# A change to a kernel

A Trainium2 kernel in Tile for eight cores. Each change is traced through the code before it is run; then its result is given, and at the end why.

## The reference

~~~python
import jax, jax.numpy as jnp
from jax import lax
import numpy as np
D_MODEL = 2048
BATCH = 1
SEQ = 512
DEPTH = 1
CONV_GROUPS = 8
CONV_WIDTH = D_MODEL // 2
CONV_K = 3
SGU_GROUPS = 8
SGU_WIDTH = D_MODEL // 2
SGU_GROUP_DIM = SGU_WIDTH // SGU_GROUPS
CHUNK = 128
N_BRANCH = 2
BRANCH_WIDTH = CONV_WIDTH
D_IN = 3 * CONV_WIDTH + 2 * SGU_WIDTH + N_BRANCH * D_MODEL
N_EXPERT_GROUPS = 4
EXPERTS_PER_GROUP = 8
N_EXPERTS = N_EXPERT_GROUPS * EXPERTS_PER_GROUP
TOP_K = 2
D_EXPERT = D_MODEL // 4
MOE_BLOCK = 128
EPS = 1e-6
kernel_name = "hybrid_conv_sgu_hmoe_block"
def rmsnorm(x, g):
    xf = x.astype(jnp.float32)
    y = xf * lax.rsqrt(jnp.mean(xf * xf, axis=-1, keepdims=True) + EPS)
    return (y * g.astype(jnp.float32)).astype(x.dtype)
def layernorm(x, g, b):
    xf = x.astype(jnp.float32)
    mu = jnp.mean(xf, axis=-1, keepdims=True)
    xc = xf - mu
    var = jnp.mean(xc * xc, axis=-1, keepdims=True)
    y = xc * lax.rsqrt(var + EPS)
    return (y * g.astype(jnp.float32) + b.astype(jnp.float32)).astype(x.dtype)
def hybrid_mixer(xn, w_in, b_gate, conv_w, ln_v_g, ln_v_b, sgu_w, sgu_b, w_branch, w_out):
    bsz, s, _ = xn.shape
    proj = xn @ w_in
    c_pre, b_post, xa, z, gates = jnp.split(
        proj, [CONV_WIDTH, 2 * CONV_WIDTH, 3 * CONV_WIDTH, 3 * CONV_WIDTH + 2 * SGU_WIDTH], axis=-1)
    xc = c_pre * xa
    xp = jnp.pad(xc, ((0, 0), (CONV_K - 1, 0), (0, 0)))
    conv = conv_w[0] * xp[:, 0:s]
    for k in range(1, CONV_K):
        conv = conv + conv_w[k] * xp[:, k:k + s]
    y_a = b_post * conv
    z = jax.nn.gelu(z)
    u, v = jnp.split(z, 2, axis=-1)
    v = layernorm(v, ln_v_g, ln_v_b)
    v = v.reshape(bsz, s // CHUNK, CHUNK, SGU_GROUPS, SGU_GROUP_DIM)
    causal = jnp.tril(jnp.ones((CHUNK, CHUNK), dtype=bool))
    ws = jnp.where(causal[None], sgu_w, jnp.zeros_like(sgu_w))
    mixed = jnp.einsum('gts,bnsgc->bntgc', ws, v) + sgu_b.T[:, :, None]
    y_b = u * mixed.reshape(bsz, s, SGU_WIDTH)
    branches = jnp.stack([y_a, y_b], axis=2)
    br = jnp.einsum('bsrw,rwd->bsrd', branches, w_branch)
    g = jax.nn.sigmoid(gates + b_gate).reshape(bsz, s, N_BRANCH, D_MODEL)
    merged = jnp.sum(g * br, axis=2)
    return merged @ w_out
def hier_moe(xn, router_g, router_g_b, router_e, router_e_b, w_gate, w_up, w_down):
    bsz, s, d = xn.shape
    n = bsz * s
    xt = xn.reshape(n, d)
    g_logits = (xt @ router_g + router_g_b).astype(jnp.float32)
    g_prob = jax.nn.softmax(g_logits, axis=-1)
    g_idx = jnp.argmax(g_logits, axis=-1)
    g_w = jnp.take_along_axis(g_prob, g_idx[:, None], axis=1)[:, 0]
    e_logits = (xt @ router_e + router_e_b).astype(jnp.float32).reshape(n, N_EXPERT_GROUPS, EXPERTS_PER_GROUP)
    e_sel = jnp.take_along_axis(e_logits, g_idx[:, None, None], axis=1)[:, 0]
    e_prob = jax.nn.softmax(e_sel, axis=-1)
    top_w, top_i = lax.top_k(e_prob, TOP_K)
    top_w = top_w / jnp.sum(top_w, axis=-1, keepdims=True)
    expert_id = (g_idx[:, None] * EXPERTS_PER_GROUP + top_i).astype(jnp.int32)
    weight = (g_w[:, None] * top_w).astype(xt.dtype)
    a = n * TOP_K
    flat_e = expert_id.reshape(a)
    flat_tok = jnp.repeat(jnp.arange(n, dtype=jnp.int32), TOP_K)
    flat_w = weight.reshape(a)
    order = jnp.argsort(flat_e)
    sorted_e = flat_e[order]
    counts = jnp.bincount(flat_e, length=N_EXPERTS).astype(jnp.int32)
    start = jnp.cumsum(counts) - counts
    padded = (counts + MOE_BLOCK - 1) // MOE_BLOCK * MOE_BLOCK
    pad_end = jnp.cumsum(padded)
    pad_start = pad_end - padded
    rank = jnp.arange(a, dtype=jnp.int32) - start[sorted_e]
    dest = pad_start[sorted_e] + rank
    p = -(-a // MOE_BLOCK) * MOE_BLOCK + N_EXPERTS * MOE_BLOCK
    buf_tok = jnp.zeros((p,), jnp.int32).at[dest].set(flat_tok[order])
    buf_w = jnp.zeros((p,), xt.dtype).at[dest].set(flat_w[order])
    n_blocks = p // MOE_BLOCK
    block_e = jnp.minimum(
        jnp.searchsorted(pad_end, jnp.arange(n_blocks, dtype=jnp.int32) * MOE_BLOCK, side='right'),
        N_EXPERTS - 1)
    xb = xt[buf_tok].reshape(n_blocks, MOE_BLOCK, d)
    def expert_block(args):
        xblk, e = args
        h = jax.nn.silu(xblk @ w_gate[e]) * (xblk @ w_up[e])
        return h @ w_down[e]
    yb = lax.map(expert_block, (xb, block_e))
    y = jax.ops.segment_sum(yb.reshape(p, d) * buf_w[:, None], buf_tok, num_segments=n)
    return y.reshape(bsz, s, d)
def setup_float32(seed: int = 0) -> dict:
    key = jax.random.key(0)
    ks = jax.random.split(key, 24)
    def nrm(k, shape, scale):
        return jax.random.normal(k, shape, jnp.float32) * scale
    d = D_MODEL
    return {
        "x": nrm(ks[0], (BATCH, SEQ, d), 1.0),
        "norm1_g": 1.0 + nrm(ks[1], (DEPTH, d), 0.02),
        "w_in": nrm(ks[2], (DEPTH, d, D_IN), d ** -0.5),
        "b_gate": nrm(ks[3], (DEPTH, N_BRANCH * d), 0.02),
        "conv_w": nrm(ks[4], (DEPTH, CONV_K, CONV_WIDTH), CONV_K ** -0.5),
        "ln_v_g": 1.0 + nrm(ks[5], (DEPTH, SGU_WIDTH), 0.02),
        "ln_v_b": nrm(ks[6], (DEPTH, SGU_WIDTH), 0.02),
        "sgu_w": nrm(ks[7], (DEPTH, SGU_GROUPS, CHUNK, CHUNK), CHUNK ** -0.5),
        "sgu_b": 1.0 + nrm(ks[8], (DEPTH, SGU_GROUPS, CHUNK), 0.02),
        "w_branch": nrm(ks[9], (DEPTH, N_BRANCH, BRANCH_WIDTH, d), BRANCH_WIDTH ** -0.5),
        "w_out": nrm(ks[10], (DEPTH, d, d), d ** -0.5),
        "norm2_g": 1.0 + nrm(ks[11], (DEPTH, d), 0.02),
        "router_g": nrm(ks[12], (DEPTH, d, N_EXPERT_GROUPS), d ** -0.5),
        "router_g_b": nrm(ks[13], (DEPTH, N_EXPERT_GROUPS), 0.01),
        "router_e": nrm(ks[14], (DEPTH, d, N_EXPERTS), d ** -0.5),
        "router_e_b": nrm(ks[15], (DEPTH, N_EXPERTS), 0.01),
        "w_gate": nrm(ks[16], (DEPTH, N_EXPERTS, d, D_EXPERT), d ** -0.5),
        "w_up": nrm(ks[17], (DEPTH, N_EXPERTS, d, D_EXPERT), d ** -0.5),
        "w_down": nrm(ks[18], (DEPTH, N_EXPERTS, D_EXPERT, d), D_EXPERT ** -0.5),
        "final_g": 1.0 + nrm(ks[19], (d,), 0.02),
    }
def reference_float32(x, norm1_g, w_in, b_gate, conv_w, ln_v_g, ln_v_b, sgu_w, sgu_b, w_branch, w_out,
              norm2_g, router_g, router_g_b, router_e, router_e_b, w_gate, w_up, w_down, final_g):
    h = x
    for l in range(DEPTH):
        h = h + hybrid_mixer(rmsnorm(h, norm1_g[l]), w_in[l], b_gate[l], conv_w[l], ln_v_g[l], ln_v_b[l],
                             sgu_w[l], sgu_b[l], w_branch[l], w_out[l])
        h = h + hier_moe(rmsnorm(h, norm2_g[l]), router_g[l], router_g_b[l], router_e[l], router_e_b[l],
                         w_gate[l], w_up[l], w_down[l])
    return rmsnorm(h, final_g)
_drawn_inputs = setup_float32
def setup_float32(seed=0):
    import zlib
    import numpy as np
    out = dict(_drawn_inputs(seed))
    spreads = {}
    factors = {'b_gate': 3.573,
     'ln_v_g': 18.981,
     'ln_v_b': 21.524,
     'sgu_b': 14.431,
     'router_g_b': 17.749,
     'router_e_b': 22.021,
     'final_g': 8.479,
     'norm2_g': 4.738}
    for name, (base, spread) in spreads.items():
        noise = np.random.default_rng([zlib.crc32(name.encode()), seed]).standard_normal(out[name].shape)
        drawn = base * np.exp(spread * noise) if base else spread * noise
        out[name] = __import__('jax').numpy.asarray(drawn.astype(out[name].dtype))
    for name, factor in factors.items():
        out[name] = (out[name] * factor).astype(out[name].dtype)
    return out
def setup_inputs():
    return {k: jnp.asarray(v).astype(jnp.bfloat16) for k, v in setup_float32(0).items()}
def reference(**inputs):
    out = reference_float32(**{k: v.astype(jnp.float32) for k, v in inputs.items()})
    return jax.tree.map(lambda v: v.astype(jnp.bfloat16), out)
~~~

## The kernel

This version passes the check below.

~~~python
import concourse.bass as bass
from concourse import mybir
from concourse.masks import make_identity
F32 = mybir.dt.float32
BF = mybir.dt.bfloat16
F16 = mybir.dt.float16
I32 = mybir.dt.int32
U32 = mybir.dt.uint32
AF = mybir.ActivationFunctionType
OP = mybir.AluOpType
AX = mybir.AxisListType
G = [list(range(8))]
KB = 1024
EPS = 1e-6
SC = 2.0 ** -6
ALL = ("core_a", "core_b", "hbm")
def input_shard_spec():
    return {
        "w_gate": (None, ALL, None, None),
        "w_up": (None, ALL, None, None),
        "w_down": (None, ALL, None, None),
        "w_branch": (None, None, None, ALL),
        "w_out": (None, None, ALL),
        "sgu_w": (None, ALL, None, None),
        "sgu_b": (None, ALL, None),
        "ln_v_g": (None, ALL),
        "ln_v_b": (None, ALL),
        "conv_w": (None, None, ALL),
    }
def kernel(tc, ins, outs):
    nc = tc.nc
    pid = nc.partition_id()
    V, S, T, P = nc.vector, nc.scalar, nc.tensor, nc.gpsimd
    ybuf = nc.dram_tensor("ybuf", [4, 8, 4, 128, 256], BF)
    loads = []
    def load(out, in_, depth=3, eng=None):
        d = (eng or nc.sync).dma_start(out=out, in_=in_)
        if depth and len(loads) >= depth:
            tc.add_manual_dep(
                d.ins, loads[-depth].ins.name,
                mybir.DependencyInfo(mybir.DependencyClass.Sync, mybir.DependencyReason.DATA),
                reason="bound the loads in flight")
        if depth:
            loads.append(d)
        return d
    win = ins["w_in"].rearrange("o (k p) n -> p (o k) n", p=128)
    with tc.sbuf_pool(name="big", bufs=1) as big, tc.sbuf_pool(name="cst", bufs=1) as cst, tc.psum_pool(name="psum", bufs=1) as pp:
        banks = [pp.tile([128, 512], F32, name="bank%d" % i) for i in range(8)]
        turn = {"ps": 0, "pst": 0}
        def ps():
            turn["ps"] += 1
            return banks[turn["ps"] % 6]
        def pst(dt):
            turn["pst"] += 1
            return banks[6 + turn["pst"] % 2][:, 0:256].bitcast(dt)
        def bt(name, shape, dt, off):
            return big.tile(shape, dt, name=name, offset=off)
        x_tok = bt("x_tok", [128, 4, 2048], BF, 0)
        y_all = bt("y_all", [128, 8, 2, 512], F16, 48 * KB)
        xnT = bt("xnT", [128, 16, 512], F16, 96 * KB)
        m_all = bt("m_all", [128, 8, 2, 512], F16, 112 * KB)
        hTok = bt("hTok", [128, 8, 4, 256], BF, 160 * KB)
        def ct(name, shape, dt):
            return cst.tile(shape, dt, name=name)
        st_all = ct("st_all", [128, 8, 24], F32)
        lg_all = ct("lg_all", [128, 8, 148], F32)
        id32 = ct("id32", [128, 128], F32)
        id16 = ct("id16", [128, 128], F16)
        rows = ct("rows", [40, 128], BF)
        cols = ct("cols", [128, 40], F32)
        lng = ct("lng", [128, 128], BF)
        lnb = ct("lnb", [128, 128], BF)
        g2bc = ct("g2bc", [128, 256], BF)
        fgbc = ct("fgbc", [128, 256], BF)
        rbias = ct("rbias", [128, 36], BF)
        rt = ct("rt", [128, 2, 36], BF)
        xmine = ct("xmine", [128, 4, 256], BF)
        wst = ct("wst", [128, 128], BF)
        wsT = ct("wsT", [128, 128], BF)
        sgb = ct("sgb", [1, 128], BF)
        ones_r = ct("ones_r", [1, 128], F16)
        ones_b = ct("ones_b", [128, 128], BF)
        tri = ct("tri", [128, 128], BF)
        iota128 = ct("iota128", [128, 128], F32)
        iota32 = ct("iota32", [128, 32], F32)
        dsc = ct("dsc", [128, 4], F32)
        h = ct("h", [128, 4, 256], F32)
        prt = ct("prt", [128, 148], F32)
        xr = ins["x"].rearrange("o (t p) d -> p (o t) d", p=128)
        A = nc.scalar
        V.memset(rows[:], 0.0)
        A.dma_start(out=rows[0:16, :], in_=ins["norm1_g"].rearrange("o (k p) -> (o k) p", p=128))
        offs = {"v": 4096, "u": 3072, "c": 0, "a": 2048, "b": 1024}
        wins = {n: bt("win_%s" % n, [128, 16, 128], BF, (16 + 4 * i) * KB) for i, n in enumerate("vucab")}
        for c in range(4):
            load(x_tok[:, :, c * 512:(c + 1) * 512], xr[:, :, c * 512:(c + 1) * 512], depth=0)
            load(wins["v"][:, c * 4:(c + 1) * 4, :], win[:, c * 4:(c + 1) * 4, bass.ds(pid * 128 + 4096, 128)], depth=0)
        for n in "ucab":
            load(wins[n][:], win[:, :, bass.ds(pid * 128 + offs[n], 128)])
        for r in range(2):
            A.dma_start(out=rows[32 + 2 * r:34 + 2 * r, :],
                        in_=ins["b_gate"][0:1, bass.ds(pid * 256 + 2048 * r, 256)].rearrange("o (k p) -> (o k) p", p=128))
        A.dma_start(out=rows[36:39, :], in_=ins["conv_w"].rearrange("o k p -> (o k) p"))
        P.dma_start(out=wst[:], in_=ins["sgu_w"].rearrange("o g t s -> t (o g s)"))
        P.dma_start(out=sgb[:], in_=ins["sgu_b"].rearrange("o g t -> o (g t)"))
        P.dma_start(out=lng[:], in_=ins["ln_v_g"].broadcast_to([128, 128]))
        P.dma_start(out=lnb[:], in_=ins["ln_v_b"].broadcast_to([128, 128]))
        gw = []
        for r in range(2):
            w = bt("wing%d" % r, [128, 16, 256], BF, (64 + 8 * r) * KB)
            load(w[:], win[:, :, bass.ds(pid * 256 + 5120 + 2048 * r, 256)])
            gw.append(w)
        w_br = bt("w_br", [128, 16, 256], BF, 80 * KB)
        load(w_br[:], ins["w_branch"].rearrange("o r (k p) n -> p (o r k) n", p=128))
        w_out = bt("w_out", [128, 16, 256], BF, 128 * KB)
        load(w_out[:], ins["w_out"].rearrange("o (k p) n -> p (o k) n", p=128))
        P.dma_start(out=xmine[:], in_=xr[:, :, bass.ds(pid * 256, 256)])
        P.dma_start(out=g2bc[:], in_=ins["norm2_g"][0:1, bass.ds(pid * 256, 256)].broadcast_to([128, 256]))
        P.dma_start(out=fgbc[:], in_=ins["final_g"].rearrange("(o d) -> o d", o=1)[0:1, bass.ds(pid * 256, 256)].broadcast_to([128, 256]))
        P.dma_start(out=rbias[:, 0:4], in_=ins["router_g_b"][0:1, :].broadcast_to([128, 4]))
        P.dma_start(out=rbias[:, 4:36], in_=ins["router_e_b"][0:1, :].broadcast_to([128, 32]))
        P.dma_start(out=rt[:, :, 0:4], in_=ins["router_g"][0, bass.ds(pid * 256, 256), :].rearrange("(k p) n -> p k n", p=128))
        P.dma_start(out=rt[:, :, 4:36], in_=ins["router_e"][0, bass.ds(pid * 256, 256), :].rearrange("(k p) n -> p k n", p=128))
        make_identity(nc, id32[:])
        V.tensor_copy(out=id16[:], in_=id32[:])
        V.memset(ones_r[:], 1.0)
        V.memset(ones_b[:], 1.0)
        P.affine_select(out=tri[:], in_=ones_b[:], pattern=[[1, 128]], compare_op=OP.is_gt, fill=0.0, base=0, channel_multiplier=-1)
        P.iota(iota128[:], pattern=[[1, 128]], base=0, channel_multiplier=0, allow_small_or_imprecise_dtypes=True)
        P.iota(iota32[:], pattern=[[1, 32]], base=0, channel_multiplier=0, allow_small_or_imprecise_dtypes=True)
        P.iota(dsc[:], pattern=[[-1, 4]], base=4, channel_multiplier=0, allow_small_or_imprecise_dtypes=True)
        nhalf = ct("nhalf", [128, 4], F32)
        V.memset(nhalf[:], -0.5)
        dsc8 = ct("dsc8", [128, 8], F32)
        P.iota(dsc8[:], pattern=[[-1, 8]], base=8, channel_multiplier=0, allow_small_or_imprecise_dtypes=True)
        with tc.collective(replica_groups=G, shared_outs=[st_all[:], y_all[:], m_all[:], lg_all[:], hTok[:]], sems=10) as cc:
            with tc.sbuf_pool(name="mix", bufs=1) as mx:
                def mt(name, shape, dt, bufs=1):
                    return mx.tile(shape, dt, name=name, tag=name, bufs=bufs)
                idb = mt("idb", [128, 128], BF)
                V.tensor_copy(out=idb[:], in_=id32[:])
                def small_cols(r0, r1):
                    pt = pst(BF)
                    T.transpose(pt[:, 0:r1 - r0], rows[r0:r1, :], idb[r0:r1, r0:r1])
                    V.tensor_copy(out=cols[:, r0:r1], in_=pt[:, 0:r1 - r0])
                small_cols(0, 16)
                junk = bt("junk", [128, 512], BF, 144 * KB)
                ssc = mt("ssc", [128, 4, 4], F32)
                ss = mt("ss", [128, 4], F32)
                pv = ps()
                for c in range(4):
                    for k in range(4 * c, 4 * c + 4):
                        p = pst(BF)
                        for t in range(4):
                            T.transpose(p[:, t * 128:(t + 1) * 128], x_tok[:, t, k * 128:(k + 1) * 128], idb[:])
                        if k % 4 == 3:
                            S.activation(out=xnT[:, k, :], in_=p[:], func=AF.Copy, scale=cols[:, k:k + 1])
                        else:
                            V.tensor_scalar(xnT[:, k, :], p[:], cols[:, k:k + 1], None, op0=OP.mult)
                        T.matmul(pv[:], lhsT=wins["v"][:, k, :], rhs=xnT[:, k, :], start=(k == 0), stop=(k == 15))
                    for t in range(4):
                        S.activation(out=junk[:], in_=x_tok[:, t, c * 512:(c + 1) * 512], func=AF.Square, accum_out=ssc[:, t, c:c + 1])
                V.tensor_reduce(out=ss[:], in_=ssc[:], axis=AX.X, op=OP.add)
                V.tensor_scalar(ss[:], ss[:], 1.0 / 2048, EPS, op0=OP.mult, op1=OP.add)
                P.tensor_tensor(out=ss[:], in0=ss[:], in1=nhalf[:], op=OP.pow)
                diag = bt("diag", [128, 4, 128], F32, 144 * KB)
                ones32 = bt("ones32", [128, 128], F32, 146 * KB)
                V.memset(ones32[:], 1.0)
                for t in range(4):
                    V.tensor_scalar(diag[:, t, :], id32[:], ss[:, t:t + 1], None, op0=OP.mult)
                prb = ps()
                T.matmul(prb[:], lhsT=ones32[:], rhs=diag[:].rearrange("p a b -> p (a b)"), start=True, stop=True)
                rbc = mt("rbc", [128, 512], F32)
                rbc2 = bt("rbc2", [128, 512], F32, 148 * KB)
                V.tensor_copy(out=rbc[:], in_=prb[:])
                V.tensor_tensor(out=rbc2[:], in0=rbc[:], in1=rbc[:], op=OP.mult)
                small_cols(32, 39)
                pt = pst(BF)
                T.transpose(pt[:, 0:128], wst[:], idb[:])
                V.tensor_copy(out=wst[:], in_=pt[:, 0:128])
                P.affine_select(out=wsT[:], in_=wst[:], pattern=[[1, 128]], compare_op=OP.is_ge, fill=0.0, base=0, channel_multiplier=-1)
                def proj(w, c0=0):
                    p = ps()
                    for k in range(16):
                        T.matmul(p[:], lhsT=w[:, k, c0:c0 + 128], rhs=xnT[:, k, :], start=(k == 0), stop=(k == 15))
                    return p
                gs = {}
                def gate(d, r):
                    pg = proj(gw[r], d * 128)
                    g = bt("g%d%d" % (d, r), [128, 512], F16, (88 + 2 * d + r) * KB)
                    tg = mt("tg", [128, 512], F32, 2)
                    V.tensor_tensor(out=tg[:], in0=pg[:], in1=rbc[:], op=OP.mult)
                    S.activation(out=g[:], in_=tg[:], func=AF.Sigmoid, bias=cols[:, 32 + 2 * r + d:33 + 2 * r + d])
                    gs[d, r] = g
                gv = mt("tg", [128, 512], F32, 2)
                V.tensor_tensor(out=gv[:], in0=pv[:], in1=rbc[:], op=OP.mult)
                S.activation(out=gv[:], in_=gv[:], func=AF.Gelu_apprx_tanh)
                pu = proj(wins["u"])
                gu = mt("gu", [128, 512], F32)
                V.tensor_tensor(out=gu[:], in0=pu[:], in1=rbc[:], op=OP.mult)
                S.activation(out=gu[:], in_=gu[:], func=AF.Gelu_apprx_tanh)
                pvt = ps()
                for t in range(4):
                    T.transpose(pvt[:, t * 128:(t + 1) * 128], gv[:, t * 128:(t + 1) * 128], id32[:])
                vt = mt("vt", [128, 4, 128], F32)
                V.tensor_copy(out=vt[:].rearrange("p a b -> p (a b)"), in_=pvt[:])
                st = mt("st", [128, 4, 6], F32)
                for t in range(4):
                    V.bn_stats(out=st[:, t, :], in_=vt[:, t, :])
                cc.remote_dma_broadcast_einops(st_all[:], st[:].rearrange("p a b -> p (a b)"), remote_sem=cc.sems[0], repeat="R p f -> S p R f")
                cc.wait_inc(cc.sems[0], 16, acquire=[st_all[:]])
                y = mt("y", [128, 2, 512], F16)
                def send_y(r):
                    cc.remote_dma_broadcast_einops(y_all[:, :, r, :], y[:, r, :], remote_sem=cc.sems[1 + r], repeat="R p f -> S p R f")
                    cc.wait_inc(cc.sems[1 + r], 16, acquire=[y_all[:, :, r, :]])
                pc = proj(wins["c"])
                cpre = bt("cpre", [128, 512], F32, 152 * KB)
                V.tensor_tensor(out=cpre[:], in0=pc[:], in1=rbc2[:], op=OP.mult)
                pxa = proj(wins["a"])
                xc = mt("xc", [128, 514], F32)
                V.memset(xc[:, 0:2], 0.0)
                V.tensor_tensor(out=xc[:, 2:514], in0=pxa[:], in1=cpre[:], op=OP.mult)
                pb = proj(wins["b"])
                cv = bt("cv", [128, 512], F32, 150 * KB)
                V.tensor_scalar(cv[:], xc[:, 0:512], cols[:, 36:37], None, op0=OP.mult)
                V.scalar_tensor_tensor(cv[:], xc[:, 1:513], cols[:, 37:38], cv[:], op0=OP.mult, op1=OP.add)
                V.scalar_tensor_tensor(cv[:], xc[:, 2:514], cols[:, 38:39], cv[:], op0=OP.mult, op1=OP.add)
                V.tensor_tensor(out=cv[:], in0=cv[:], in1=rbc[:], op=OP.mult)
                mv = mt("mv", [128, 4, 2], F32)
                vh = bt("vh", [128, 4, 128], F16, 154 * KB)
                sta = st_all[:].rearrange("p r (t s) -> p r t s", s=6)
                for t in range(4):
                    V.bn_aggr(out=mv[:, t, :], in_=sta[:, :, t, :])
                V.tensor_scalar(mv[:, :, 1], mv[:, :, 1], EPS, None, op0=OP.add)
                P.tensor_tensor(out=mv[:, :, 1], in0=mv[:, :, 1], in1=nhalf[:], op=OP.pow)
                for t in range(4):
                    V.tensor_scalar(vt[:, t, :], vt[:, t, :], mv[:, t, 0:1], mv[:, t, 1:2], op0=OP.subtract, op1=OP.mult)
                V.tensor_tensor(out=vt[:], in0=vt[:], in1=lng[:].unsqueeze(1).broadcast_to([128, 4, 128]), op=OP.mult)
                V.tensor_tensor(out=vh[:], in0=vt[:], in1=lnb[:].unsqueeze(1).broadcast_to([128, 4, 128]), op=OP.add)
                V.scalar_tensor_tensor(y[:, 0, :], pb[:], SC, cv[:], op0=OP.mult, op1=OP.mult)
                send_y(0)
                pm = ps()
                for t in range(4):
                    T.matmul(pm[:, t * 128:(t + 1) * 128], lhsT=vh[:, t, :], rhs=wsT[:], start=True, stop=False)
                    T.matmul(pm[:, t * 128:(t + 1) * 128], lhsT=ones_r[:], rhs=sgb[:], start=False, stop=True)
                V.scalar_tensor_tensor(y[:, 1, :], pm[:], SC, gu[:], op0=OP.mult, op1=OP.mult)
                send_y(1)
                for d in range(2):
                    for r in range(2):
                        gate(d, r)
                m = bt("m", [128, 2, 512], F16, 136 * KB)
                for d in range(2):
                    tmp = []
                    for r in range(2):
                        pbr = ps()
                        for k in range(8):
                            T.matmul(pbr[:], lhsT=w_br[:, r * 8 + k, d * 128:(d + 1) * 128], rhs=y_all[:, k, r, :], start=(k == 0), stop=(k == 7))
                        tt = bt("br%d" % r, [128, 512], F32, (138 + 2 * r) * KB)
                        V.tensor_tensor(out=tt[:], in0=pbr[:], in1=gs[d, r][:], op=OP.mult)
                        tmp.append(tt)
                    V.tensor_tensor(out=m[:, d, :], in0=tmp[0][:], in1=tmp[1][:], op=OP.add)
                    cc.remote_dma_broadcast_einops(m_all[:, :, d, :], m[:, d, :], remote_sem=cc.sems[3 + d], repeat="R p f -> S p R f")
                    cc.wait_inc(cc.sems[3 + d], 16, acquire=[m_all[:, :, d, :]])
                hg = bt("hg", [128, 4, 256], F16, 152 * KB)
                hb = bt("hb", [128, 4, 256], BF, 154 * KB)
                hgT = bt("hgT", [128, 2, 512], F16, 156 * KB)
                jh = bt("jh", [128, 256], BF, 158 * KB)
                V.tensor_scalar(xmine[:], xmine[:], SC, None, op0=OP.mult)
                pl = ps()
                phs = [ps() for t in range(4)]
                for d in range(2):
                    for t in range(4):
                        for r in range(8):
                            T.matmul(phs[t][:, 0:256], lhsT=m_all[:, r, d, t * 128:(t + 1) * 128], rhs=w_out[:, 2 * r + d, :], start=(d + r == 0), stop=(d + r == 8))
                for t in range(4):
                    ph = phs[t]
                    V.tensor_tensor(out=h[:, t, :], in0=ph[:, 0:256], in1=xmine[:, t, :], op=OP.add)
                    V.tensor_tensor(out=hg[:, t, :], in0=h[:, t, :], in1=g2bc[:], op=OP.mult)
                    S.activation(out=jh[:], in_=h[:, t, :], func=AF.Square, accum_out=prt[:, 144 + t:145 + t])
                    pt = pst(F16)
                    for d in range(2):
                        T.transpose(pt[:, d * 128:(d + 1) * 128], hg[:, t, d * 128:(d + 1) * 128], id16[:])
                    S.copy(out=hgT[:, :, t * 128:(t + 1) * 128], in_=pt[:, 0:256].rearrange("p (d c) -> p d c", d=2))
                    V.tensor_copy(out=hb[:, t, :], in_=hg[:, t, :])
                    for d in range(2):
                        T.matmul(pl[:, t * 36:(t + 1) * 36], lhsT=hgT[:, d, t * 128:(t + 1) * 128], rhs=rt[:, d, :], start=(d == 0), stop=(d == 1))
                    if t == 3:
                        V.tensor_copy(out=prt[:, 0:144], in_=pl[:, 0:144])
                        cc.remote_dma_broadcast_einops(lg_all[:], prt[:], remote_sem=cc.sems[5], repeat="R p f -> S p R f")
                        cc.wait_inc(cc.sems[5], 16, acquire=[lg_all[:]])
                    cc.remote_dma_broadcast_einops(hTok[:, :, t, :], hb[:, t, :], remote_sem=cc.sems[6 + t], repeat="R p f -> S p R f")
                    cc.wait_inc(cc.sems[6 + t], 16, acquire=[hTok[:, :, t, :]])
        wg, wu, wd = [], [], []
        for e in range(4):
            o = 48 * KB * (e % 3)
            a = bt("wg%d" % e, [128, 16, 512], BF, o)
            b = bt("wu%d" % e, [128, 16, 512], BF, o + 16 * KB)
            c = bt("wd%d" % e, [128, 4, 2048], BF, o + 32 * KB)
            for w, n in ((a, "w_gate"), (b, "w_up")):
                src = ins[n][0, e].rearrange("(k p) n -> p k n", p=128)
                for q in range(4):
                    load(w[:, q * 4:(q + 1) * 4, :], src[:, q * 4:(q + 1) * 4, :])
            src = ins["w_down"][0, e].rearrange("(k p) n -> p k n", p=128)
            for q in range(4):
                load(c[:, q:q + 1, :], src[:, q:q + 1, :])
            wg.append(a), wu.append(b), wd.append(c)
        fin = bt("fin", [128, 8, 1024], BF, 48 * KB)
        ssf = ct("ssf", [128, 8, 4], F32)
        with tc.collective(replica_groups=G, shared_outs=[ybuf[:], fin[:], ssf[:]], sems=6) as cc, \
                tc.sbuf_pool(name="moe", bufs=1) as mo:
            def mt(name, shape, dt, bufs=1):
                return mo.tile(shape, dt, name=name, tag=name, bufs=bufs)
            if True:
                lg = mt("lg", [128, 148], F32)
                V.tensor_reduce(out=lg[:], in_=lg_all[:].rearrange("p r f -> p f r"), axis=AX.X, op=OP.add)
                rstd = mt("rstd", [128, 4], F32)
                V.tensor_scalar(rstd[:], lg[:, 144:148], 1.0 / 2048, EPS * SC * SC, op0=OP.mult, op1=OP.add)
                P.tensor_tensor(out=rstd[:], in0=rstd[:], in1=nhalf[:], op=OP.pow)
                L = mt("L", [128, 4, 36], F32)
                V.tensor_tensor(out=L[:], in0=lg[:, 0:144].rearrange("p (t n) -> p t n", n=36), in1=rstd[:].unsqueeze(2).broadcast_to([128, 4, 36]), op=OP.mult)
                V.tensor_tensor(out=L[:], in0=L[:], in1=rbias[:].unsqueeze(1).broadcast_to([128, 4, 36]), op=OP.add)
                def first_max(src, n, dscore, name):
                    mxv = mt(name + "m", [128, 4], F32)
                    V.tensor_reduce(out=mxv[:], in_=src, axis=AX.X, op=OP.max)
                    oh = mt(name + "o", [128, 4, n], F32)
                    V.tensor_tensor(out=oh[:], in0=src, in1=mxv[:].unsqueeze(2).broadcast_to([128, 4, n]), op=OP.is_equal)
                    V.tensor_tensor(out=oh[:], in0=oh[:], in1=dscore.unsqueeze(1).broadcast_to([128, 4, n]), op=OP.mult)
                    m2 = mt(name + "n", [128, 4], F32)
                    V.tensor_reduce(out=m2[:], in_=oh[:], axis=AX.X, op=OP.max)
                    V.tensor_tensor(out=oh[:], in0=oh[:], in1=m2[:].unsqueeze(2).broadcast_to([128, 4, n]), op=OP.is_equal)
                    return mxv, oh
                gm, goh = first_max(L[:, :, 0:4], 4, dsc[:], "g")
                ex = mt("ex", [128, 4, 4], F32)
                V.tensor_tensor(out=ex[:], in0=L[:, :, 0:4], in1=gm[:].unsqueeze(2).broadcast_to([128, 4, 4]), op=OP.subtract)
                S.activation(out=ex[:], in_=ex[:], func=AF.Exp)
                gwt = mt("gwt", [128, 4], F32)
                V.tensor_reduce(out=gwt[:], in_=ex[:], axis=AX.X, op=OP.add)
                V.reciprocal(out=gwt[:], in_=gwt[:])
                el4 = mt("el4", [128, 4, 4, 8], F32)
                V.tensor_tensor(out=el4[:], in0=L[:, :, 4:36].rearrange("p t (g j) -> p t g j", j=8), in1=goh[:].unsqueeze(3).broadcast_to([128, 4, 4, 8]), op=OP.mult)
                es = mt("es", [128, 4, 8], F32)
                V.tensor_reduce(out=es[:], in_=el4[:].rearrange("p t g j -> p t j g"), axis=AX.X, op=OP.add)
                m1, o1 = first_max(es[:], 8, dsc8[:], "a")
                V.scalar_tensor_tensor(es[:], o1[:], -1e30, es[:], op0=OP.mult, op1=OP.add)
                m2, o2 = first_max(es[:], 8, dsc8[:], "b")
                w1 = mt("w1", [128, 4], F32)
                w2 = mt("w2", [128, 4], F32)
                V.tensor_tensor(out=w2[:], in0=m2[:], in1=m1[:], op=OP.subtract)
                S.activation(out=w2[:], in_=w2[:], func=AF.Exp)
                V.tensor_scalar(w1[:], w2[:], 1.0, None, op0=OP.add)
                V.reciprocal(out=w1[:], in_=w1[:])
                V.scalar_tensor_tensor(w1[:], w1[:], SC, gwt[:], op0=OP.mult, op1=OP.mult)
                V.tensor_tensor(out=w2[:], in0=w2[:], in1=w1[:], op=OP.mult)
                M1 = mt("M1", [128, 4, 4, 8], F32)
                M2 = mt("M2", [128, 4, 4, 8], F32)
                M = mt("M", [128, 4, 32], BF)
                for Mi, oi in ((M1, o1), (M2, o2)):
                    V.tensor_tensor(out=Mi[:], in0=goh[:].unsqueeze(3).broadcast_to([128, 4, 4, 8]), in1=oi[:].unsqueeze(2).broadcast_to([128, 4, 4, 8]), op=OP.mult)
                V.tensor_tensor(out=M[:], in0=M1[:].rearrange("p t g j -> p t (g j)"), in1=M2[:].rearrange("p t g j -> p t (g j)"), op=OP.add)
                pk = banks[7][:, 0:160].rearrange("p (t e) -> p t e", e=32)
                for t in range(5):
                    if t < 4:
                        T.matmul(pk[:, t, :], lhsT=tri[:], rhs=M[:, t, :], start=True, stop=(t == 0))
                    for u in range(t):
                        T.matmul(pk[:, t, :], lhsT=ones_b[:], rhs=M[:, u, :], start=(t == 4 and u == 0), stop=(u == t - 1))
                rk = mt("rk", [128, 5, 32], F32)
                V.tensor_copy(out=rk[:], in_=pk)
                cnt = mt("cnt", [1, 4], F32)
                cnti = mt("cnti", [1, 4], I32)
                V.tensor_scalar(cnt[:], rk[0:1, 4, bass.ds(pid * 4, 4)], 1.0, 128.0, op0=OP.max, op1=OP.min)
                V.tensor_copy(out=cnti[:], in_=cnt[:])
                r1 = mt("r1", [128, 4, 4], F32)
                V.tensor_scalar(r1[:], rk[:, 0:4, bass.ds(pid * 4, 4)], 1.0, None, op0=OP.add)
                V.tensor_tensor(out=r1[:], in0=r1[:], in1=M[:, :, bass.ds(pid * 4, 4)], op=OP.mult)
                V.tensor_scalar(r1[:], r1[:], -1.0, None, op0=OP.add)
                sel = mt("sel", [128, 4, 4, 128], BF)
                for e in range(4):
                    for t in range(4):
                        V.tensor_scalar(sel[:, e, t, :], iota128[:], r1[:, t, e:e + 1], rstd[:, t:t + 1], op0=OP.is_equal, op1=OP.mult)
                rowi = mt("rowi", [128, 4, 2], U32)
                for j, Mi in enumerate((M1, M2)):
                    Mv = Mi[:].rearrange("p t g j -> p t (g j)")
                    tm = mt("tm", [128, 4, 32], F32)
                    ro = mt("ro", [128, 4], F32)
                    hi = mt("hi", [128, 4], F32)
                    h2 = mt("h2", [128, 4], F32)
                    V.tensor_tensor(out=tm[:], in0=Mv, in1=rk[:, 0:4, :], op=OP.mult)
                    V.tensor_reduce(out=ro[:], in_=tm[:], axis=AX.X, op=OP.add)
                    V.tensor_scalar(hi[:], ro[:], 128.0, 3968.0, op0=OP.is_ge, op1=OP.mult)
                    for lim in (256.0, 384.0):
                        V.tensor_scalar(h2[:], ro[:], lim, 3968.0, op0=OP.is_ge, op1=OP.mult)
                        V.tensor_tensor(out=hi[:], in0=hi[:], in1=h2[:], op=OP.add)
                    V.tensor_tensor(out=ro[:], in0=ro[:], in1=hi[:], op=OP.add)
                    V.tensor_tensor(out=tm[:], in0=Mv, in1=iota32[:].unsqueeze(1).broadcast_to([128, 4, 32]), op=OP.mult)
                    V.tensor_reduce(out=hi[:], in_=tm[:], axis=AX.X, op=OP.add)
                    V.scalar_tensor_tensor(rowi[:, :, j], hi[:], 128.0, ro[:], op0=OP.mult, op1=OP.add)
            if True:
                psel = [banks[i][:].rearrange("p (a b) -> p a b", b=128) for i in range(4)]
                pgu = [banks[4 + i][:].rearrange("p (a b) -> p a b", b=128) for i in range(2)]
                pdn = banks[6:8]
                xsel = bt("xsel", [128, 4, 16, 128], BF, 144 * KB)
                srs = []
                for e in range(4):
                    rn = T.value_load(cnti[0:1, e:e + 1], min_val=1, max_val=128)
                    sr = T.shape_register(e)
                    T.move_shape([sr], [[(1, rn)]])
                    srs.append(sr)
                def select(e):
                    sr = srs[e]
                    for q in range(4):
                        for k4 in range(4):
                            k = q * 4 + k4
                            for t in range(4):
                                T.matmul(psel[q][:, k4, :].shape_from_register(sr), lhsT=hTok[:, k // 2, t, (k % 2) * 128:(k % 2 + 1) * 128],
                                         rhs=sel[:, e, t, :].shape_from_register(sr), start=(t == 0), stop=(t == 3))
                        (V.tensor_copy if q % 2 else S.copy)(out=xsel[:, e, q * 4:(q + 1) * 4, :], in_=psel[q])
                def expert(e):
                    sr = srs[e]
                    for w, p in ((wg, pgu[0]), (wu, pgu[1])):
                        for j in range(4):
                            for k in range(16):
                                T.matmul(p[:, j, :].shape_from_register(sr), lhsT=w[e][:, k, j * 128:(j + 1) * 128],
                                         rhs=xsel[:, e, k, :].shape_from_register(sr), start=(k == 0), stop=(k == 15))
                    sg = mt("sg", [128, 4, 128], F32)
                    hT = mt("hT", [128, 4, 128], BF, 2)
                    S.activation(out=sg[:], in_=pgu[0], func=AF.Silu)
                    V.tensor_tensor(out=hT[:], in0=pgu[1], in1=sg[:], op=OP.mult)
                    ye = bt("ye%d" % e, [128, 4, 512], BF, (160 + 4 * (e % 2)) * KB)
                    for n in range(4):
                        p = pdn[n % 2]
                        for j in range(4):
                            T.matmul(p[:], lhsT=hT[:, j, :], rhs=wd[e][:, j, n * 512:(n + 1) * 512], start=(j == 0), stop=(j == 3))
                        (V.tensor_copy if n % 2 else S.copy)(out=ye[:, n, :], in_=p[:])
                    cc.remote_dma_broadcast_einops(ybuf[0, :, e], ye[:].rearrange("p a (b c) -> p (a b) c", c=256), remote_sem=cc.sems[e], rearrange="R p S c -> S R p c")
                    cc.wait_inc(cc.sems[e], 16, acquire=[ybuf[0, :, e]])
                for e in range(4):
                    select(e)
                for e in range(4):
                    expert(e)
                fout = bt("fout", [128, 4, 256], BF, 168 * KB)
                pss = mt("pss", [128, 4], F32)
                jk = mt("jk", [128, 256], BF)
                yrows = ybuf[:].rearrange("a b c p f -> (a b c p) f")
                gt = [[bt("gt%d%d" % (t, j), [128, 256], BF, 170 * KB + 512 * (2 * t + j)) for j in range(2)] for t in range(4)]
                for t in range(4):
                    for j, w in enumerate((w1, w2)):
                        P.indirect_dma_start(out=gt[t][j][:], out_offset=None, in_=yrows,
                                             in_offset=bass.IndirectOffsetOnAxis(ap=rowi[:, t, j:j + 1], axis=0))
                        V.scalar_tensor_tensor(h[:, t, :], gt[t][j][:], w[:, t:t + 1], h[:, t, :], op0=OP.mult, op1=OP.add)
                    S.activation(out=jk[:], in_=h[:, t, :], func=AF.Square, accum_out=pss[:, t:t + 1])
                    V.tensor_tensor(out=fout[:, t, :], in0=h[:, t, :], in1=fgbc[:], op=OP.mult)
                cc.remote_dma_broadcast_einops(ssf[:], pss[:], remote_sem=cc.sems[4], repeat="R p f -> S p R f")
                cc.wait_inc(cc.sems[4], 16, acquire=[ssf[:]])
                cc.remote_dma_broadcast_einops(fin[:], fout[:].rearrange("p t c -> p (t c)"), remote_sem=cc.sems[5], repeat="R p f -> S p R f")
                cc.wait_inc(cc.sems[5], 16, acquire=[fin[:]])
                rs = mt("rs", [128, 4], F32)
                V.tensor_reduce(out=rs[:], in_=ssf[:].rearrange("p r t -> p t r"), axis=AX.X, op=OP.add)
                V.tensor_scalar(rs[:], rs[:], 1.0 / 2048, EPS * SC * SC, op0=OP.mult, op1=OP.add)
                P.tensor_tensor(out=rs[:], in0=rs[:], in1=nhalf[:], op=OP.pow)
                o = bt("o", [128, 4, 8, 256], BF, 64 * KB)
                orr = outs[0].rearrange("o (t p) d -> p (o t) d", p=128)
                fv = fin[:].rearrange("p r (t c) -> p t r c", c=256)
                for t in range(4):
                    if t % 2:
                        S.activation(out=o[:, t], in_=fv[:, t], func=AF.Copy, scale=rs[:, t:t + 1])
                    else:
                        V.tensor_scalar(o[:, t], fv[:, t], rs[:, t:t + 1], None, op0=OP.mult)
                    nc.sync.dma_start(out=orr[:, t, :], in_=o[:, t].rearrange("p r c -> p (r c)"))
~~~

## The check

Each version is built for the chip and then run in the instruction-level simulator with its race detector on. The run must end, and the outputs must be finite and agree with the reference within bounds. A version can fail by a data race, a semaphore race, a deadlock, NaN or inf, wrong values, a read of memory that it has not written, or a refusal by the build. The simulator fills memory that was never written with NaN and refuses most reads of bytes that still belong to an earlier tile. Tile gives a tile its slot at its first write; tiles of one tag take their slots in the order in which the code first writes them, while other ready work may be reordered; a deadlock over slots is found when the kernel is built.

## Change 1, to the kernel above

~~~diff
--- before.py
+++ after.py
@@ -33,13 +33,18 @@
     V, S, T, P = nc.vector, nc.scalar, nc.tensor, nc.gpsimd
     ybuf = nc.dram_tensor("ybuf", [4, 8, 4, 128, 256], BF)
     loads = []
-    def load(out, in_, depth=3, eng=None):
+    def load(out, in_, depth=3, eng=None, after=None):
         d = (eng or nc.sync).dma_start(out=out, in_=in_)
         if depth and len(loads) >= depth:
             tc.add_manual_dep(
                 d.ins, loads[-depth].ins.name,
                 mybir.DependencyInfo(mybir.DependencyClass.Sync, mybir.DependencyReason.DATA),
                 reason="bound the loads in flight")
+        if after is not None:
+            tc.add_manual_dep(
+                d.ins, after.ins.name,
+                mybir.DependencyInfo(mybir.DependencyClass.Sync, mybir.DependencyReason.DATA),
+                reason="leave the queues to the exchange")
         if depth:
             loads.append(d)
         return d
@@ -86,6 +91,20 @@
         dsc = ct("dsc", [128, 4], F32)
         h = ct("h", [128, 4, 256], F32)
         prt = ct("prt", [128, 148], F32)
+        make_identity(nc, id32[:])
+        V.tensor_copy(out=id16[:], in_=id32[:])
+        V.memset(ones_r[:], 1.0)
+        V.memset(ones_b[:], 1.0)
+        P.affine_select(out=tri[:], in_=ones_b[:], pattern=[[1, 128]], compare_op=OP.is_gt, fill=0.0, base=0, channel_multiplier=-1)
+        P.iota(iota128[:], pattern=[[1, 128]], base=0, channel_multiplier=0, allow_small_or_imprecise_dtypes=True)
+        P.iota(iota32[:], pattern=[[1, 32]], base=0, channel_multiplier=0, allow_small_or_imprecise_dtypes=True)
+        P.iota(dsc[:], pattern=[[-1, 4]], base=4, channel_multiplier=0, allow_small_or_imprecise_dtypes=True)
+        nhalf = ct("nhalf", [128, 4], F32)
+        V.memset(nhalf[:], -0.5)
+        dsc8 = ct("dsc8", [128, 8], F32)
+        P.iota(dsc8[:], pattern=[[-1, 8]], base=8, channel_multiplier=0, allow_small_or_imprecise_dtypes=True)
+        idb = ct("idb", [128, 128], BF)
+        V.tensor_copy(out=idb[:], in_=id32[:])
         xr = ins["x"].rearrange("o (t p) d -> p (o t) d", p=128)
         A = nc.scalar
         V.memset(rows[:], 0.0)
@@ -121,24 +140,10 @@
         P.dma_start(out=rbias[:, 4:36], in_=ins["router_e_b"][0:1, :].broadcast_to([128, 32]))
         P.dma_start(out=rt[:, :, 0:4], in_=ins["router_g"][0, bass.ds(pid * 256, 256), :].rearrange("(k p) n -> p k n", p=128))
         P.dma_start(out=rt[:, :, 4:36], in_=ins["router_e"][0, bass.ds(pid * 256, 256), :].rearrange("(k p) n -> p k n", p=128))
-        make_identity(nc, id32[:])
-        V.tensor_copy(out=id16[:], in_=id32[:])
-        V.memset(ones_r[:], 1.0)
-        V.memset(ones_b[:], 1.0)
-        P.affine_select(out=tri[:], in_=ones_b[:], pattern=[[1, 128]], compare_op=OP.is_gt, fill=0.0, base=0, channel_multiplier=-1)
-        P.iota(iota128[:], pattern=[[1, 128]], base=0, channel_multiplier=0, allow_small_or_imprecise_dtypes=True)
-        P.iota(iota32[:], pattern=[[1, 32]], base=0, channel_multiplier=0, allow_small_or_imprecise_dtypes=True)
-        P.iota(dsc[:], pattern=[[-1, 4]], base=4, channel_multiplier=0, allow_small_or_imprecise_dtypes=True)
-        nhalf = ct("nhalf", [128, 4], F32)
-        V.memset(nhalf[:], -0.5)
-        dsc8 = ct("dsc8", [128, 8], F32)
-        P.iota(dsc8[:], pattern=[[-1, 8]], base=8, channel_multiplier=0, allow_small_or_imprecise_dtypes=True)
         with tc.collective(replica_groups=G, shared_outs=[st_all[:], y_all[:], m_all[:], lg_all[:], hTok[:]], sems=10) as cc:
             with tc.sbuf_pool(name="mix", bufs=1) as mx:
                 def mt(name, shape, dt, bufs=1):
                     return mx.tile(shape, dt, name=name, tag=name, bufs=bufs)
-                idb = mt("idb", [128, 128], BF)
-                V.tensor_copy(out=idb[:], in_=id32[:])
                 def small_cols(r0, r1):
                     pt = pst(BF)
                     T.transpose(pt[:, 0:r1 - r0], rows[r0:r1, :], idb[r0:r1, r0:r1])
@@ -290,6 +295,7 @@
                         cc.wait_inc(cc.sems[5], 16, acquire=[lg_all[:]])
                     cc.remote_dma_broadcast_einops(hTok[:, :, t, :], hb[:, t, :], remote_sem=cc.sems[6 + t], repeat="R p f -> S p R f")
                     cc.wait_inc(cc.sems[6 + t], 16, acquire=[hTok[:, :, t, :]])
+                last_send = cc.last_trigger
         wg, wu, wd = [], [], []
         for e in range(4):
             o = 48 * KB * (e % 3)
@@ -299,23 +305,24 @@
             for w, n in ((a, "w_gate"), (b, "w_up")):
                 src = ins[n][0, e].rearrange("(k p) n -> p k n", p=128)
                 for q in range(4):
-                    load(w[:, q * 4:(q + 1) * 4, :], src[:, q * 4:(q + 1) * 4, :])
+                    load(w[:, q * 4:(q + 1) * 4, :], src[:, q * 4:(q + 1) * 4, :], after=last_send if e else None)
             src = ins["w_down"][0, e].rearrange("(k p) n -> p k n", p=128)
             for q in range(4):
-                load(c[:, q:q + 1, :], src[:, q:q + 1, :])
+                load(c[:, q:q + 1, :], src[:, q:q + 1, :], after=last_send if e else None)
             wg.append(a), wu.append(b), wd.append(c)
-        fin = bt("fin", [128, 8, 1024], BF, 48 * KB)
-        ssf = ct("ssf", [128, 8, 4], F32)
-        with tc.collective(replica_groups=G, shared_outs=[ybuf[:], fin[:], ssf[:]], sems=6) as cc, \
+        fin = bt("fin", [128, 8, 4, 258], BF, 48 * KB)
+        with tc.collective(replica_groups=G, shared_outs=[ybuf[:], fin[:]], sems=8) as cc, \
                 tc.sbuf_pool(name="moe", bufs=1) as mo:
             def mt(name, shape, dt, bufs=1):
                 return mo.tile(shape, dt, name=name, tag=name, bufs=bufs)
             if True:
                 lg = mt("lg", [128, 148], F32)
-                V.tensor_reduce(out=lg[:], in_=lg_all[:].rearrange("p r f -> p f r"), axis=AX.X, op=OP.add)
+                lgr = lg_all[:].rearrange("p r f -> p f r")
+                V.tensor_reduce(out=lg[:, 144:148], in_=lgr[:, 144:148, :], axis=AX.X, op=OP.add)
                 rstd = mt("rstd", [128, 4], F32)
                 V.tensor_scalar(rstd[:], lg[:, 144:148], 1.0 / 2048, EPS * SC * SC, op0=OP.mult, op1=OP.add)
                 P.tensor_tensor(out=rstd[:], in0=rstd[:], in1=nhalf[:], op=OP.pow)
+                V.tensor_reduce(out=lg[:, 0:144], in_=lgr[:, 0:144, :], axis=AX.X, op=OP.add)
                 L = mt("L", [128, 4, 36], F32)
                 V.tensor_tensor(out=L[:], in0=lg[:, 0:144].rearrange("p (t n) -> p t n", n=36), in1=rstd[:].unsqueeze(2).broadcast_to([128, 4, 36]), op=OP.mult)
                 V.tensor_tensor(out=L[:], in0=L[:], in1=rbias[:].unsqueeze(1).broadcast_to([128, 4, 36]), op=OP.add)
@@ -437,32 +444,29 @@
                     select(e)
                 for e in range(4):
                     expert(e)
-                fout = bt("fout", [128, 4, 256], BF, 168 * KB)
-                pss = mt("pss", [128, 4], F32)
+                fout = bt("fout", [128, 4, 258], BF, 168 * KB)
                 jk = mt("jk", [128, 256], BF)
+                sq = mt("sq", [128, 4], F32)
+                rs = mt("rs", [128, 4], F32)
+                o = bt("o", [128, 4, 8, 256], BF, 72 * KB)
+                orr = outs[0].rearrange("o (t p) d -> p (o t) d", p=128)
                 yrows = ybuf[:].rearrange("a b c p f -> (a b c p) f")
-                gt = [[bt("gt%d%d" % (t, j), [128, 256], BF, 170 * KB + 512 * (2 * t + j)) for j in range(2)] for t in range(4)]
+                gt = [[bt("gt%d%d" % (t, j), [128, 256], BF, 171 * KB + 512 * (2 * t + j)) for j in range(2)] for t in range(4)]
                 for t in range(4):
                     for j, w in enumerate((w1, w2)):
                         P.indirect_dma_start(out=gt[t][j][:], out_offset=None, in_=yrows,
                                              in_offset=bass.IndirectOffsetOnAxis(ap=rowi[:, t, j:j + 1], axis=0))
+                for t in range(4):
+                    for j, w in enumerate((w1, w2)):
                         V.scalar_tensor_tensor(h[:, t, :], gt[t][j][:], w[:, t:t + 1], h[:, t, :], op0=OP.mult, op1=OP.add)
-                    S.activation(out=jk[:], in_=h[:, t, :], func=AF.Square, accum_out=pss[:, t:t + 1])
-                    V.tensor_tensor(out=fout[:, t, :], in0=h[:, t, :], in1=fgbc[:], op=OP.mult)
-                cc.remote_dma_broadcast_einops(ssf[:], pss[:], remote_sem=cc.sems[4], repeat="R p f -> S p R f")
-                cc.wait_inc(cc.sems[4], 16, acquire=[ssf[:]])
-                cc.remote_dma_broadcast_einops(fin[:], fout[:].rearrange("p t c -> p (t c)"), remote_sem=cc.sems[5], repeat="R p f -> S p R f")
-                cc.wait_inc(cc.sems[5], 16, acquire=[fin[:]])
-                rs = mt("rs", [128, 4], F32)
-                V.tensor_reduce(out=rs[:], in_=ssf[:].rearrange("p r t -> p t r"), axis=AX.X, op=OP.add)
-                V.tensor_scalar(rs[:], rs[:], 1.0 / 2048, EPS * SC * SC, op0=OP.mult, op1=OP.add)
-                P.tensor_tensor(out=rs[:], in0=rs[:], in1=nhalf[:], op=OP.pow)
-                o = bt("o", [128, 4, 8, 256], BF, 64 * KB)
-                orr = outs[0].rearrange("o (t p) d -> p (o t) d", p=128)
-                fv = fin[:].rearrange("p r (t c) -> p t r c", c=256)
-                for t in range(4):
-                    if t % 2:
-                        S.activation(out=o[:, t], in_=fv[:, t], func=AF.Copy, scale=rs[:, t:t + 1])
-                    else:
-                        V.tensor_scalar(o[:, t], fv[:, t], rs[:, t:t + 1], None, op0=OP.mult)
+                    S.activation(out=jk[:], in_=h[:, t, :], func=AF.Square, accum_out=fout[:, t, 256:258].bitcast(F32))
+                    V.tensor_tensor(out=fout[:, t, 0:256], in0=h[:, t, :], in1=fgbc[:], op=OP.mult)
+                    cc.remote_dma_broadcast_einops(fin[:, :, t, :], fout[:, t, :], remote_sem=cc.sems[4 + t], repeat="R p f -> S p R f")
+                    cc.wait_inc(cc.sems[4 + t], 16, acquire=[fin[:, :, t, :]])
+                for t in range(4):
+                    V.tensor_reduce(out=sq[:, t:t + 1], in_=fin[:, :, t, 256:258].bitcast(F32).rearrange("p r f -> p (r f)"), axis=AX.X, op=OP.add)
+                    V.tensor_scalar(sq[:, t:t + 1], sq[:, t:t + 1], 1.0 / 2048, EPS * SC * SC, op0=OP.mult, op1=OP.add)
+                    S.activation(out=sq[:, t:t + 1], in_=sq[:, t:t + 1], func=AF.Sqrt)
+                    V.reciprocal(out=rs[:, t:t + 1], in_=sq[:, t:t + 1])
+                    V.tensor_scalar(o[:, t], fin[:, :, t, 0:256], rs[:, t:t + 1], None, op0=OP.mult)
                     nc.sync.dma_start(out=orr[:, t, :], in_=o[:, t].rearrange("p r c -> p (r c)"))
~~~

### Trace

1. Hunks in order.
 - `load` gains `after`, one more Sync edge.
 - The constants block (`make_identity` to `dsc8`) moves above the first DMAs; `idb` moves from pool "mix" to "cst".
 - `last_send = cc.last_trigger` at the end of the first collective.
 - Expert loads for e = 1..3 take `after=last_send`.
 - `fin` becomes [128, 8, 4, 258] BF at 48 KB, `ssf` goes, `sems=8`.
 - The `lg` reduction splits into columns 144:148 and 0:144.
 - The tail: `fout` [128, 4, 258], `gt` at 171 KB, `o` at 72 KB, gathers hoisted, four `fin` broadcasts on sems 4..7, Sqrt plus reciprocal for `rs`.

2. Moved constants. `id32` is written by `make_identity` before `idb` and `id16` read it; `ones_b` is set before `affine_select` makes `tri`. `idb[r0:r1, r0:r1]` is first used in `small_cols(0, 16)`, later in the code. Nothing in the block reads a loaded buffer. Every writer still precedes its reader.

3. Space. The sum is close to 208 KiB, so bytes are needed. Big pool: `hTok` ends at 176 KB = 180224. Cst with 32-byte padding: 768 + 4736 (`st_all`, `lg_all`) + 768 (`id32`, `id16`) + 416 (`rows`, `cols`) + 512 + 1024 (`lng`..`fgbc`) + 96 + 160 + 2048 (`rbias`, `rt`, `xmine`) + 1536 (`wst` to `tri`, six of 256) + 640 (iotas) + 32 + 4096 + 608 (`dsc`, `h`, `prt`) + 32 + 32 + 256 (`nhalf`, `dsc8`, `idb`) = 17760. Mix: 64 + 32 + 2048 + 4096 + 2048 + 2048 + 96 + 2048 + 2080 + 32 = 14592. Total 212576 against about 212,800. Before the change `idb` counted in mix and `ssf` (128) in cst, 212704 in all. The new version needs 128 bytes less. The moe pool swaps `pss` for `sq`, both 16 bytes; `rs` was there already.

4. Gated loads. Could `after=last_send` close a cycle? The trigger of the `hTok` t = 3 send depends on `hb`, `phs`, `m_all`, `w_out` and the peers. None of these needs an expert load: `w_out` and the projection weights are issued earlier on the same queue, and no later SP transfer feeds the first collective. The depth edge of load n points to load n-3, issued earlier. First gated load: `wg1` q = 0, with an edge to one `wd0` piece and one to the trigger. Middle: `wu2` waits on earlier loads and the same trigger. Last: `wd3` q = 3, additionally on the release of `wd0` by `expert(0)`, which needs only e = 0 weights, and those are not gated. All the manual edges point backwards, and `expert(0)` needs no gated load. `last_trigger` itself belongs to the builder; its definition is not printed.

5. Does enlarged `fin` trample live weights? Size 8·4·258·2 = 16512 bytes, so 49152 to 65664: all of `wg1` (48 to 64 KB) and 128 bytes of `wu1`. A peer writes `fin` only after its gathers, which read `ybuf` behind the acquires of sems 0..3, each with every core's share. This core's `ye3` send follows `expert(3)`, whose matmuls come after those of `expert(1)` on the in-order TensorE queue (the Trainium skill's page on TensorE says matmuls start and complete in program order). So `wu1` is fully read before a peer can reach its first 128 bytes. If the collective's readiness for `fin` waits on release of its slot, it now waits on `wu1` as well as `wg1`; both are last read in `expert(1)`, whose computation needs no receipt from this collective. `ye0` and `ye1` occupy separate slots, so `expert(1)` does not wait for the first send to drain. No cycle.

6. Other offsets. `fout`: 4·516 = 2064 bytes from 168 KB, ending at 170 KB + 16; `gt` runs 171 to 175 KB, within `hTok`'s old 160 to 176 KB. `ye` stays in 160 to 168 KB. `hTok` is last read in `select(3)`, earlier than the gathers. `o` is 16 KB at 72 to 88 KB, over `wu1`/`wd1`, last read in `expert(1)`; it does not meet `fin`, which ends at 64 KB + 128.

7. `lg` split. `lg[:, 144:148]` is reduced and feeds `rstd`; `lg[:, 0:144]` is reduced before `L` reads it. All 148 columns are written.

8. The packed statistic. `accum_out=fout[:, t, 256:258].bitcast(F32)`: byte offset 516t + 512, i.e. 512, 1028, 1544, 2060, all multiples of 4, which meets the element alignment that the Trainium skill's SBUF page asks. Reading: `fin[:, :, t, 256:258].bitcast(F32)` has r step 1032 BF = 516 F32 and start (258t + 256)/2, a whole number; shape [128, 8, 1]. The rearrange merges r with a dimension of size 1, so one step of 516 describes it. The reduction yields [128, 1] over 8 ranks, the same sum that `ssf` gave.

9. Does sending float bits as BF make a NaN? The low half of an fp32 can show an all-ones bf16 exponent, about one value in 256. The broadcast has BF at both ends, so it casts nothing and moves bytes; no compute instruction reads columns 256:258 as BF, since the scaling reads `fin[:, :, t, 0:256]`. Only a finite check on raw DMA bytes would object, and the printed lines show none. This stays as residual risk.

10. Semaphores. Sends e = 0..3 use sems 0..3; the tail uses 4 + t = 4, 5, 6, 7 of 8. Each is used once with `wait_inc` 16. For t = 0 the acquire covers `fin[:, :, 0, :]`, for t = 3 `fin[:, :, 3, :]`; each read names exactly its own t. The removed waits on `ssf` and old `fin` go with their buffers.

11. Tail order. Eight gathers fill eight distinct `gt` tiles, then the adds read `gt[t][j]` with `w1`, `w2` as before. `h[:, t, :]` is complete before Square and the `fgbc` product. `jk` is rewritten on one engine and never read. `fout[:, t, :]` has both parts written before its broadcast: 256 columns by VectorE, two by ScalarE.

12. Arithmetic. `sq` = sum/2048 + EPS·SC², then Sqrt, then VectorE reciprocal: the same value as pow(-0.5). The Trainium skill's ScalarE page gives sqrt a loose budget but a measured 58 ULP on [1, 2), far below bf16 rounding. The argument is positive. `rs[:, t:t+1]` is written before the scaling reads it, and `o[:, t]` is fully written before its DMA.

13. Weighing. No certain fault remains. The riskiest new access is the fp32 sum riding in bf16 columns 256:258, closed by `.bitcast(F32)` at both writer and reader with offsets that divide by 4; next comes `fin` over `wu1`, closed by the `ybuf` acquires. The forecast is that the version passes.

Verdict before the run: it passes the check (chance of passing: 73 in 100).

### Result

The version produced NaN or inf.

~~~text
concourse.bass_interp.WorkerFailure: Worker process crashed during simulation: 2 (exit code 1), 4 (exit code 1), 5 (exit code 1), 6 (exit code 1), 7 (exit code 1), 8 (exit code 1)
Worker 2 raised bass_rust.NonfiniteError: fout_1851 has 3 nan elements, 0.009084302325581396%
(The other workers' errors are in this exception's `raised`, and on stderr.)
~~~

## Trying a fix

Step 9 already found this fault. 3 of 33024 elements is the printed 0.009084302325581396%, and 33024 is 128·258, one BF slice `fout[:, t, :]`: likely its broadcast checks it for finiteness. F32 carriers keep that check meaningful, as every finite BF pair is a finite F32 word.

~~~diff
--- before.py
+++ after.py
@@ -311,5 +311,5 @@
                 load(c[:, q:q + 1, :], src[:, q:q + 1, :], after=last_send if e else None)
             wg.append(a), wu.append(b), wd.append(c)
-        fin = bt("fin", [128, 8, 4, 258], BF, 48 * KB)
+        fin = bt("fin", [128, 8, 4, 129], F32, 48 * KB)
         with tc.collective(replica_groups=G, shared_outs=[ybuf[:], fin[:]], sems=8) as cc, \
                 tc.sbuf_pool(name="moe", bufs=1) as mo:
@@ -445,5 +445,5 @@
                 for e in range(4):
                     expert(e)
-                fout = bt("fout", [128, 4, 258], BF, 168 * KB)
+                fout = bt("fout", [128, 4, 129], F32, 168 * KB)
                 jk = mt("jk", [128, 256], BF)
                 sq = mt("sq", [128, 4], F32)
@@ -460,13 +460,13 @@
                     for j, w in enumerate((w1, w2)):
                         V.scalar_tensor_tensor(h[:, t, :], gt[t][j][:], w[:, t:t + 1], h[:, t, :], op0=OP.mult, op1=OP.add)
-                    S.activation(out=jk[:], in_=h[:, t, :], func=AF.Square, accum_out=fout[:, t, 256:258].bitcast(F32))
-                    V.tensor_tensor(out=fout[:, t, 0:256], in0=h[:, t, :], in1=fgbc[:], op=OP.mult)
+                    S.activation(out=jk[:], in_=h[:, t, :], func=AF.Square, accum_out=fout[:, t, 128:129])
+                    V.tensor_tensor(out=fout[:].bitcast(BF)[:, t, 0:256], in0=h[:, t, :], in1=fgbc[:], op=OP.mult)
                     cc.remote_dma_broadcast_einops(fin[:, :, t, :], fout[:, t, :], remote_sem=cc.sems[4 + t], repeat="R p f -> S p R f")
                     cc.wait_inc(cc.sems[4 + t], 16, acquire=[fin[:, :, t, :]])
                 for t in range(4):
-                    V.tensor_reduce(out=sq[:, t:t + 1], in_=fin[:, :, t, 256:258].bitcast(F32).rearrange("p r f -> p (r f)"), axis=AX.X, op=OP.add)
+                    V.tensor_reduce(out=sq[:, t:t + 1], in_=fin[:, :, t, 128:129].rearrange("p r f -> p (r f)"), axis=AX.X, op=OP.add)
                     V.tensor_scalar(sq[:, t:t + 1], sq[:, t:t + 1], 1.0 / 2048, EPS * SC * SC, op0=OP.mult, op1=OP.add)
                     S.activation(out=sq[:, t:t + 1], in_=sq[:, t:t + 1], func=AF.Sqrt)
                     V.reciprocal(out=rs[:, t:t + 1], in_=sq[:, t:t + 1])
-                    V.tensor_scalar(o[:, t], fin[:, :, t, 0:256], rs[:, t:t + 1], None, op0=OP.mult)
+                    V.tensor_scalar(o[:, t], fin[:].bitcast(BF)[:, :, t, 0:256], rs[:, t:t + 1], None, op0=OP.mult)
                     nc.sync.dma_start(out=orr[:, t, :], in_=o[:, t].rearrange("p r c -> p (r c)"))
~~~

The sum now travels as a real F32 number. The 256 BF values travel as 128 words whose upper halves are finite BF numbers, so no word has an all-ones exponent. Rows stay 516 bytes, so offsets, space and semaphore counts are unchanged. The new risk is the bitcast of whole four-dimensional tiles from F32 to BF; the banks already do this in two dimensions. A fault on the receiving side, which no worker is shown to reach, remains possible. Chance of passing: 85 in 100.

The patched version passed the check.

The pass confirms that the all-BF view of the packed sum was what the check refused; the patched version was not run on a chip. The same bytes travel to the same places, so the patch only quiets the check. It gives up nothing: the packing, the four sends and the gated loads stay. Of the accesses to `fout`, only the broadcast names all 258 columns of one slice, so the element count points to it. Of the two tiles that the patch bitcasts whole, `fin` has four dimensions and `fout` has three. No other printed transfer carries fp32 and bf16 values in one operand; the PSUM banks are viewed in both dtypes, but nothing sends them.

## Why change 1 failed

The deciding rule follows from the element count and from the repair that passed: an operand that is read is, as a rule, tested for finiteness in the dtype of its access, even for a transfer such as this broadcast. Seen as bf16, the low half of an fp32 has an all-ones exponent for about one pattern in 256, nearly always a NaN. Before the change `pss` and `ssf` were F32 tiles with a broadcast of their own, and `fout` held only bf16 values.

On a chip the broadcast, BF at both ends, would only move bytes, and readers bitcast back to F32, so only the checker objects.

The trace in hindsight. Step 9 asked the right question and closed it wrongly: "Only a finite check on raw DMA bytes would object, and the printed lines show none." The check is not a kernel line. Its description asks for finite outputs and also lists NaN or inf among the failures without limiting it to the outputs, so the assumption that a byte move escapes it was unsupported. Step 9's own rate of one in 256, times 128 partitions, four slices and eight cores, gives about 16 expected patterns per run: near certainty once operands are checked, yet it was left as "residual risk". Step 13 then closed the access on `.bitcast(F32)` at writer and reader, passing over the send between them, which carries no bitcast.

The ordering in step 5 and the byte offsets in step 8 hold, and the patched version rests on both unchanged.

To carry over. When fp32 values are packed into columns of a bf16 tile, check the dtype of the view through which every operand in between is read, transfers included: through a bf16 view the simulator's finite check reads the low halves as bf16, and about one in 256 is NaN or inf.
